# A change to a kernel

A Trainium2 kernel in Tile. Each change is traced through the code before it is run; then its result is given, and at the end why.

## The inputs

From the reference program:

~~~python
D_MODEL = 1024
BATCH = 1
SEQ = 256
DEPTH = 2
N_HEADS = 16
HEAD_DIM = 64
N_KV_HEADS = 4
ROT_DIM = HEAD_DIM // 4
ROPE_THETA = 500000.0
MOBA_BLOCK = 256
MOBA_TOPK = 3
MOBA_QCHUNK = 32
WINDOW = 128
D_FF = 2816
CONV_W = 3
N_A = DEPTH // 2
N_B = DEPTH - N_A
EPS = 1e-6
NEG = -1e30
DEPTH_2 = 1
CHUNK = 64
A_HEADS = 8
A_DK = 128
A_DV = 256
CONV_W_2 = 4
B_HEADS = 4
B_DK = 256
B_DV = 512
ROPE_BASE = 10000.0
D_FF_2 = 4 * D_MODEL
A_QK = A_HEADS * A_DK
A_V = A_HEADS * A_DV
B_QK = B_HEADS * B_DK
B_V = B_HEADS * B_DV
IN_SIZES = (A_QK, A_QK, A_V, A_V, A_HEADS, A_HEADS, B_QK, B_QK, B_V, B_V, D_MODEL, D_MODEL)
D_IN = sum(IN_SIZES)
_drawn_inputs = setup_inputs
def setup_inputs(seed=0):
    out = dict(first_inputs(seed))
    for name, value in second_inputs(seed + 1).items():
        if name != "x":
            out[name + "_2"] = value
    return out
def setup_inputs(seed=0):
    import zlib
    import numpy as np
    out = dict(_drawn_inputs(seed))
    spreads = {}
    factors = {'attn_norm': 8.0, 'kv_norm': 8.0, 'sinks_b': 46.691, 'ffn_norm': 2.977, 'conv_b': 5.948}
    for name, (base, spread) in spreads.items():
        noise = np.random.default_rng([zlib.crc32(name.encode()), seed]).standard_normal(out[name].shape)
        drawn = base * np.exp(spread * noise) if base else spread * noise
        out[name] = __import__('jax').numpy.asarray(drawn.astype(out[name].dtype))
    for name, factor in factors.items():
        out[name] = (out[name] * factor).astype(out[name].dtype)
    return out
~~~

## The kernel

This version passes the check below. Parts that the changes do not touch are left out, as marked.

~~~python
from contextlib import ExitStack
import numpy as np
import concourse.bass as bass
import concourse.tile as tile
from concourse import mybir
from concourse._compat import with_exitstack
F32 = mybir.dt.float32
F32R = mybir.dt.float32r
BF = mybir.dt.bfloat16
I32 = mybir.dt.int32
U8 = mybir.dt.uint8
AF = mybir.ActivationFunctionType
OP = mybir.AluOpType
def pause(n):
    for _ in range(n):
        yield
T = 256
D = 1024
EPS = 1e-6
LEVELS = 5
LA = 3
HB = 6
RAW = 4
N_RN = (0, 1, 1, 5)
N_SY = (0, 6, 4, 4, 3)
N_STAT = (0, 3, 5, 2, 5)
N_AD0 = (4, 0, 0, 0, 0, 0, 0, 2)
N_AD1 = (3, 2, 1, 3, 0, 0, 2, 0)
N_CONV4 = (0, 1, 2, 2)
N_M1 = (1, 1, 2, 3)
MAGIC = 12582912.0
GAP_X, GAP_W = 112, 112
SWAP = list(range(8, 16)) + list(range(8)) + list(range(16, 32))
QB_HEADS = [(p, 4 + p) for p in range(4)] + [(8 + p, 12 + p) for p in range(4)]
PRM = [("g_attn0", 8), ("g_attn1", 8), ("g_kv", 8), ("g_ffn0", 8), ("g_ffn1", 8), ("g_fin", 8),
       ("g_mixpre", 8), ("g_mixpost", 8), ("g_mlppre", 8),
       ("cw0", 132), ("cw1", 132), ("cb0", 44), ("cb1", 44), ("conv_a", 128),
       ("norm_a", 2), ("norm_b", 16), ("a_log", 8), ("dt_bias", 8), ("sinks", 16),
       ("invf", 1), ("sgn", 1)]
CST = [("ident", 128), ("le", 128), ("gt", 128), ("decw", 4 * 256), ("cosb", 256), ("sinb", 256)]
def offsets(spec):
    out, o = {}, 0
    for n, w in spec:
        out[n] = (o, o + w)
        o += w
    return out, o
PRM_O, PRM_N = offsets(PRM)
CST_O, CST_N = offsets(CST)
PRM_A = PRM_O["cw0"][0]
CST_A = CST_O["decw"][0]
@with_exitstack
def body(ctx: ExitStack, tc: tile.TileContext, a):
    nc = tc.nc
    V, S, PE, G = nc.vector, nc.scalar, nc.tensor, nc.gpsimd
    ctx.enter_context(tc.manual_schedule())
    one = ctx.enter_context(tc.tile_pool(name="one", bufs=1))
    wk = ctx.enter_context(tc.tile_pool(name="wk", bufs=2))
    ps = ctx.enter_context(tc.tile_pool(name="ps", bufs=1, space=bass.MemoryType.PSUM))
    def T1(shape, dt=F32, name=None):
        return one.tile(shape, dt, name=name)
    def TW(shape, tag, bufs=2, dt=F32):
        return wk.tile(shape, dt, name=tag, tag=tag, bufs=bufs)
    side = {"n": 0, "dbusy": False}
    taken = {"w": [], "s": [], "d": []}
    BANKS = {"w": 2, "s": 2, "d": 4}
    def PT(tag="side"):
        if tag == "side":
            age = {t: taken[t][-BANKS[t]] if len(taken[t]) >= BANKS[t] else 0 for t in "sd"}
            tag = "s" if side["dbusy"] or deferred or age["s"] <= age["d"] else "d"
        side["n"] += 1
        taken[tag].append(side["n"])
        return ps.tile([128, 512], F32, name="ps_" + tag, tag=tag, bufs=BANKS[tag])
    xT = T1([128, 8, T], name="xT")
    T1([128, GAP_X], name="gap")
    TW([128, GAP_W], "gap", 1)
    XH, XL = T1([128, 8, T], F32R, "XH"), T1([128, 8, T], F32R, "XL")
    OH, OL = T1([128, 16, T], F32R, "OH"), T1([128, 16, T], F32R, "OL")
    REG = T1([128, 4096], name="REG")
    prm, cst = T1([128, PRM_N], name="prm"), T1([128, CST_N], name="cst")
    lvl = T1([128, LEVELS, 32], U8, "lvl")
    def P_(n, i=None):
        lo, hi = PRM_O[n]
        return prm[:, lo:hi] if i is None else prm[:, lo + i:lo + i + 1]
    def C_(n):
        lo, hi = CST_O[n]
        return cst[:, lo:hi]
    nc.scalar.dma_start(prm[:, :PRM_A], a["prm"][:, :PRM_A])
    def load_x(b):
        nc.sync.dma_start(xT[:, 2 * b:2 * b + 2], a["x"][:, 2 * b:2 * b + 2])
    load_x(0)
    ident = C_("ident")
    ones = T1([128, 1], name="ones")
    V.memset(ones, 1.0)
    warm = T1([128, 1], name="warm")
    S.copy(warm, ones)
    mhalf = T1([128, 16], name="mhalf")
    V.memset(mhalf, -0.5)
    half = T1([128, 2], name="half")
    V.memset(half, 0.5)
    EPS2 = T1([128, 2], name="EPS2")
    V.memset(EPS2, EPS)
    def bc(ap, n):
        return ap[:, None, :].to_broadcast([ap.shape[0], n, ap.shape[1]])
    def v2(t):
        return t.rearrange("p (a b) -> p a b", a=2)
    def mm(out, lhsT, rhs, start, stop):
        PE.matmul(out, lhsT, rhs, start=start, stop=stop, skip_group_check=True)
    def cp(eng, out, in_, scale=None):
        if eng == "S":
            S.activation(out, in_, AF.Copy, scale=scale) if scale is not None else S.copy(out, in_)
        elif scale is None:
            V.tensor_copy(out, in_)
        else:
            V.tensor_scalar(out, in_, scale, None, op0=OP.mult)
    def tr(out, in_):
        PE.transpose(out, in_, ident)
    chunks, pieces, halves = [], [], []
    raws = {}
    parts = {}
    state = {"dma": 0, "hi": 0, "lo": 0, "part": 0}
    where, last_of = {}, []
    deferred = []
    class Chunk:
        def __init__(self, src, cols, npieces, mm, pre=None, post=None):
            self.src, self.cols, self.np, self.mm = src, cols, npieces, mm
            self.pre, self.post = pre, post or {}
            self.bank = None
            self.g = min(2, npieces)
    def add(ck):
        ck.i = len(chunks)
        chunks.append(ck)
        return ck
    def order():
        for ck in chunks:
            pieces.extend((ck, s) for s in range(ck.np))
            halves.extend((ck, s) for s in range(0, ck.np, ck.g))
        where.update({(ck.i, s + j): n for n, (ck, s) in enumerate(halves) for j in range(ck.g)})
        last_of.extend([0] * len(halves))
        for i, (ck, s) in enumerate(pieces):
            last_of[where[ck.i, s]] = i
    def emit_dma(n):
        ck, s = halves[n]
        w = ck.cols // ck.np * ck.g
        raws[n] = TW([128, 1024], "raw", RAW)
        c = s * ck.cols // ck.np
        nc.sync.dma_start(raws[n][:, :w], ck.src[:, c:c + w])
    def emit_hi(n):
        ck, s = halves[n]
        w = ck.cols // ck.np * ck.g
        hi = TW([128, 1024], "hi", LA + 1, F32R)
        S.activation(hi[:, :w], raws[n][:, :w], AF.Copy)
        parts[n] = [hi, w]
    def emit_lo(n, c):
        hi, w = parts[n][:2]
        if c == 0:
            parts[n].append(TW([128, 1024], "lo", LA + 1, F32R))
        lo = parts[n][2]
        c = slice(c, min(c + 512, w))
        V.tensor_tensor(lo[:, c], raws[n][:, c], hi[:, c].bitcast(F32), op=OP.subtract)
        if c.stop < w:
            return c.stop
        raws.pop(n)
        parts[n] = (hi, lo)
        return 0
    def load_w():
        emit_dma(state["dma"])
        state["dma"] += 1
    def ahead(i):
        while state["dma"] < len(halves) and state["dma"] < state["lo"] + RAW:
            load_w()
        done = False
        if state["lo"] < state["hi"]:
            state["part"] = emit_lo(state["lo"], state["part"])
            done = True
            if state["part"]:
                return True
            state["lo"] += 1
        if state["hi"] < len(halves) and (state["hi"] < LA + 1 or last_of[state["hi"] - LA - 1] < i):
            emit_hi(state["hi"])
            state["hi"] += 1
            done = True
        return done
    def weights(i, ck, s):
        n = where[ck.i, s]
        while state["lo"] < n or state["lo"] == n and state["part"] <= s % ck.g * 512:
            assert ahead(i - 1)
        hi, lo = parts[n][0], parts[n][-1]
        w = ck.cols // ck.np
        c = slice(s % ck.g * w, s % ck.g * w + w)
        if last_of[n] == i:
            del parts[n]
        return hi[:, c], lo[:, c]
    active, running, used = [], [], {}
    def start(gen):
        active.append(gen)
        return gen
    def step(gen):
        running.append(gen)
        try:
            next(gen)
        except StopIteration:
            active.remove(gen)
        running.pop()
    def others():
        for g in list(active):
            if g in active and g not in running:
                step(g)
    def drain(gen):
        while gen in active:
            step(gen)
    RING = {"y": 2, "qk": 3, "qn": 2, "v": 4, "zg": 4, "DD": 2, "nLT": 2, "AT": 2, "z": 1}
    def hold(shape, tag):
        while used.get(tag, 0) >= RING[tag]:
            others()
        used[tag] = used.get(tag, 0) + 1
        if tag == "z":
            return REG[:, 3072:4096].rearrange("p (h t c) -> p h t c", h=2, t=2)
        return TW(shape, tag, RING[tag])
    def free(*tags):
        for t in tags:
            used[t] -= 1
    def wbank(more=0):
        if len(deferred) + more >= 6:
            drain(cur["stat"])
            late()
        return PT("w" if len(deferred) + more < 2 else "d")
    def waiting():
        return cur["stat"] in active or cur.get("kv") in active
    def late(n=99):
        while deferred and n:
            deferred.pop(0)()
            n -= 1
    def wpost(post):
        def f(bank):
            if waiting():
                deferred.append(lambda: post(bank))
            else:
                late()
                post(bank)
        return f
    def drain_all():
        while active:
            others()
    def products(todo, xl_last=False):
        for j in (0, 2, 1) if xl_last else (0, 1, 2):
            for o, a0, a1, b0, b1, first, last in todo:
                mm(o, *((a0, b0), (a0, b1), (a1, b0))[j], first and j == 0, last and j == 2)
    def W_chunk(src, xs, post, pre=None, bank=None):
        def m(ck, s, hi, lo):
            xh, xl = xs
            if s == 0:
                ck.bank = PT(bank) if bank else wbank()
            todo = []
            for kk in range(2):
                k = 2 * s + kk
                for f in range(2):
                    c = slice(kk * 256 + f * 128, kk * 256 + f * 128 + 128)
                    todo.append((ck.bank[:, f * T:(f + 1) * T], hi[:, c], lo[:, c], xh[:, k], xl[:, k], k == 0 and f == 0, k == 7))
            products(todo, s == 0 and 0)
        return add(Chunk(src, 2048, 4, m, pre, {3: lambda ck: wpost(post)(ck.bank)}))
    def X_chunk(src, xs, post, pre=None):
        def m(ck, s, hi, lo):
            xh, xl = xs
            if s == 0:
                ck.bank = wbank()
            todo = []
            for kk in range(2):
                k = 2 * s + kk
                for t in range(2):
                    c = slice(kk * T, kk * T + T)
                    tt = slice(t * 128, t * 128 + 128)
                    todo.append((ck.bank[:, t * T:(t + 1) * T], xh[:, k, tt], xl[:, k, tt], hi[:, c], lo[:, c], k == 0 and t == 0, k == 7))
            products(todo, True)
        return add(Chunk(src, 2048, 4, m, pre, {3: lambda ck: wpost(post)(ck.bank)}))
    def N_chunk(src, xs, n, post):
        def m(ck, s, hi, lo):
            xh, xl = xs
            ck.bank = PT("d")
            o = ck.bank[:n, :T]
            for k in range(8):
                c = slice(k * n, k * n + n)
                mm(o, hi[:, c], xh[:, k], k == 0, False)
                mm(o, hi[:, c], xl[:, k], False, False)
                mm(o, lo[:, c], xh[:, k], False, k == 7)
        return add(Chunk(src, 8 * n, 1, m, None, {0: lambda ck: wpost(post)(ck.bank)}))
    class DGroup:
        pass
    def D_chunk(grp, src, c, n, ops, post=None, pre=None, done=None):
        def m(ck, s, hi, lo):
            if c == 0:
                if s == 0:
                    if deferred:
                        drain(cur["stat"])
                        late()
                    grp.banks = [None] * 4
                    side["dbusy"] = True
                grp.banks[s] = PT("d")
            todo = []
            for kk in range(2):
                for f in range(2):
                    w = slice(kk * 256 + f * 128, kk * 256 + f * 128 + 128)
                    todo.append((grp.banks[s][:, f * T:(f + 1) * T], hi[:, w], lo[:, w], *ops(2 * c + kk),
                                 c == 0 and kk == 0 and f == 0, c == n - 1 and kk == 1))
            products(todo)
        p = {}
        def dpost(s):
            if s == 3:
                side["dbusy"] = False
            post(s, grp.banks[s])
        if c == n - 1:
            for s in range(4):
                p[s] = (lambda s: lambda ck: dpost(s))(s)
        elif done is not None:
            p[3] = lambda ck: done(c)
        return add(Chunk(src, 2048, 4, m, pre, p))
    def D_tail(grp, src, n, ops, post, pre=None):
        for j in range(2):
            def m(ck, s, hi, lo, j=j):
                bank = grp.banks[2 * j + s // 2]
                todo = []
                for kk in range(2):
                    for f in range(2):
                        w = slice(kk * 256 + f * 128, kk * 256 + f * 128 + 128)
                        todo.append((bank[:, f * T:(f + 1) * T], hi[:, w], lo[:, w],
                                     *ops(2 * (n - 2) + 2 * (s % 2) + kk), False, s % 2 == 1 and kk == 1))
                products(todo)
            def dpost(b):
                if b == 3:
                    side["dbusy"] = False
                post(b, grp.banks[b])
            add(Chunk(src[j], 2048, 4, m, pre if j == 0 else None,
                      {1: lambda ck, j=j: dpost(2 * j), 3: lambda ck, j=j: dpost(2 * j + 1)}))
    def W_pair(src, xs, posts):
        xh, xl = xs
        banks = []
        def mk(j):
            def m(ck, s, hi, lo):
                k = 4 * j + s
                if k == 0:
                    banks.extend([wbank(), wbank(1)])
                todo = []
                for g in range(2):
                    for f in range(2):
                        c = slice(g * 256 + f * 128, g * 256 + f * 128 + 128)
                        todo.append((banks[g][:, f * T:(f + 1) * T], hi[:, c], lo[:, c], xh[:, k], xl[:, k],
                                     k == 0 and f == 0, k == 7))
                products(todo, k == 0)
            return m
        def done(ck):
            for g in range(2):
                wpost(posts[g])(banks[g])
        add(Chunk(src[0], 2048, 4, mk(0)))
        add(Chunk(src[1], 2048, 4, mk(1), None, {3: done}))
    def X_pair(src, xs, posts):
        xh, xl = xs
        banks = []
        def mk(j):
            def m(ck, s, hi, lo):
                k = 4 * j + s
                if k == 0:
                    banks.extend([wbank(), wbank(1)])
                todo = []
                for t in range(2):
                    tt = slice(t * 128, t * 128 + 128)
                    todo.append((banks[t], xh[:, k, tt], xl[:, k, tt], hi, lo, k == 0, k == 7))
                products(todo, True)
            return m
        def done(ck):
            for t in range(2):
                wpost(posts[t])(banks[t])
        add(Chunk(src[0], 2048, 4, mk(0)))
        add(Chunk(src[1], 2048, 4, mk(1), None, {3: done}))
    def slots(t):
        return OH[:, t % 16], OL[:, t % 16]
    def split_gain(k, g, hi, lo):
        S.activation(hi, xT[:, k], AF.Copy, scale=g)
        V.scalar_tensor_tensor(lo, xT[:, k], g, hi.bitcast(F32), op0=OP.mult, op1=OP.subtract)
    def split(src, hi, lo):
        S.activation(hi, src, AF.Copy)
        yield
        V.tensor_tensor(lo, src, hi.bitcast(F32), op=OP.subtract)
    class Norm:
        def __init__(self, tag="nacc"):
            self.acc, self.tag = None, tag
        def room(self, b):
            if b == 0:
                self.acc = TW([128, 512], self.tag, RING.get(self.tag, 1))
                return self.acc
            return TW([128, 512], "sq")
        def feed(self, b, sq):
            if b in (1, 2):
                V.tensor_tensor(self.acc, self.acc, sq, op=OP.add)
            if b == 2:
                V.tensor_tensor(self.acc[:, :T], self.acc[:, :T], self.acc[:, T:], op=OP.add)
            self.sq = sq
        def sums(self, out):
            sum_ch(out, [self.acc[:, :T], self.sq[:, :T], self.sq[:, T:]])
    def sum_ch(out, parts):
        for t in range(2):
            for j in range(0, 128, 32):
                for i, x in enumerate(parts):
                    c = t * 128 + j
                    mm(out[j:j + 32, t:t + 1], x[:, c:c + 32], ones, i == 0, i == len(parts) - 1)
    def square(src, sq=None):
        if sq is None:
            sq = TW([128, 512], "sq")
        S.activation(sq, src, AF.Square)
        return sq
    def rows(tok, n, bank):
        for t in range(n):
            tr(bank[:, t * 128:t * 128 + 128], tok[:, t:t + 1].to_broadcast([128, 128]))
    RB = T1([128, T], name="RB")
    RTOK = T1([128, 2], name="RTOK")
    def renorm():
        xn = {}
        def lo(k):
            V.tensor_tensor(XL[:, k:k + 2], xn[k], XH[:, k:k + 2].bitcast(F32), op=OP.subtract)
            free("qn")
        for k in range(0, 8, 2):
            yield from pause(N_RN[k // 2])
            xn[k] = hold([128, 2, T], "qn")
            V.tensor_tensor(xn[k], TG[:, k:k + 2], bc(RB, 2), op=OP.mult)
            S.activation(XH[:, k:k + 2], xn[k], AF.Copy)
            if k:
                lo(k - 2)
        lo(6)
    def stat(norm):
        ni[0] += 1
        n = ni[0]
        yield from pause(N_SY[n])
        p = PT("s")
        norm.sums(p)
        m = TW([128, 2], "tok2", 4)
        V.tensor_scalar(m, p[:, :2], 1.0 / D, EPS, op0=OP.mult, op1=OP.add)
        G.tensor_tensor(RTOK, m, mhalf[:, :2], op=OP.pow)
        yield from pause(N_STAT[n])
        p = PT("s")
        rows(RTOK, 2, p)
        S.copy(RB, p[:, :T])
    cur = {}
    ni = [0]
    CT, ST = T1([128, T], name="CT"), T1([128, T], name="ST")
    CR, SR = T1([128, T], name="CR"), T1([128, T], name="SR")
    def angles():
        posi, kq, pf, ang = SR.bitcast(I32), CR, CT, ST
        yield from pause(4)
        c1 = 6.28125
        c2 = float(np.float32(np.round((2 * np.pi - c1) * 2 ** 20) / 2 ** 20))
        c3 = float(np.float32(2 * np.pi - c1 - c2))
        pi = float(np.float32(3.1415925))
        V.tensor_copy(pf, posi)
        V.tensor_scalar(ang, pf, P_("invf"), None, op0=OP.mult)
        yield from pause(4)
        V.tensor_scalar(kq, ang, float(np.float32(0.15915494309189535)), MAGIC, op0=OP.mult, op1=OP.add)
        V.tensor_scalar(kq, kq, MAGIC, None, op0=OP.subtract)
        yield from pause(4)
        for c in (c1, c2, c3):
            V.scalar_tensor_tensor(ang, kq, -c, ang, op0=OP.mult, op1=OP.add)
        V.tensor_scalar(ang, ang, -pi, pi, op0=OP.max, op1=OP.min)
        V.scalar_tensor_tensor(pf, ang, -1.0, ang, op0=OP.mult, op1=OP.max)
        V.tensor_scalar(pf, pf, -1.0, float(np.float32(np.pi / 2)), op0=OP.mult, op1=OP.add)
        yield from pause(3)
        S.activation(CT, pf, AF.Sin)
        S.activation(ST, ang, AF.Sin)
        yield from pause(3)
        V.tensor_scalar(ST, ST, P_("sgn"), None, op0=OP.mult)
        masks2()
    def rope_rows():
        V.tensor_tensor(CR, CT, RB, op=OP.mult)
        V.tensor_tensor(SR, ST, RB, op=OP.mult)
    def rope(bank, out, C, S_):
        sw, t1 = TW([128, 512], "u"), TW([128, 512], "y")
        V.stream_shuffle(sw, bank, mask=SWAP)
        V.tensor_tensor(v2(t1), v2(bank), bc(C, 2), op=OP.mult)
        V.tensor_tensor(v2(sw), v2(sw), bc(S_, 2), op=OP.mult)
        V.tensor_tensor(out, v2(t1), v2(sw), op=OP.add)
    MF, MW = T1([128, 256], BF, "MF"), T1([128, 256], BF, "MW")
    identb = T1([128, 128], BF, "identb")
    maskB = MW[:, 0:128]
    def masks2():
        t = TW([128, T], "e")
        V.tensor_tensor(t[:, :128], C_("le"), ident, op=OP.subtract)
        V.memset(MF[:, :128], 0.0)
        for m in (MF, MW):
            V.tensor_scalar(m[:, 128:], t[:, :128], -1e30, None, op0=OP.mult)
        V.tensor_tensor(t[:, 128:], C_("gt"), ident, op=OP.add)
        V.tensor_scalar(maskB, t[:, 128:], -1e30, None, op0=OP.mult)
        V.tensor_copy(identb, ident)
        for o in BLOCKS:
            V.tensor_copy(ident32[o], ident[o, o])
        for t in FULL:
            G.memset(t[0], 0.0)
            G.memset(t[1], 0.0)
    def attend(q, k, v, slot, window=False, sink=None, delay=0, done=False):
        yield from pause(delay + 1)
        mx = TW([128, 4], "mx", 4)
        nm = TW([128, 4], "nm", 4)
        sums = TW([128, 4], "sums", 4)
        e = [TW([128, 384], "h", HB) for _ in range(2)]
        qbs = ((0, slice(0, 128), MW[:, 128:256]), (1, slice(128, 384), MW if window else MF))
        for h in range(2):
            r = slice(64 * h, 64 * h + 64)
            b = PT()
            mm(b[:, 0:128], q[r, 0:128], k[r, 0:128], True, False)
            mm(b[:, 128:384], q[r, 128:256], k[r, 0:256], True, False)
            for qb, c, m in qbs:
                i = 2 * h + qb
                V.tensor_tensor_reduce(e[h][:, c], b[:, c], m, 0.125, -3e38 if sink is None else P_("sinks", sink + h),
                                       op0=OP.add, op1=OP.max, accum_out=mx[:, i:i + 1])
        if done:
            free("qk")
        V.tensor_scalar(nm, mx, -1.0, None, op0=OP.mult)
        for h in range(2):
            for qb, c, _ in qbs:
                i = 2 * h + qb
                S.activation(e[h][:, c], e[h][:, c], AF.Exp, bias=nm[:, i:i + 1], accum_out=sums[:, i:i + 1])
        if sink is not None:
            es = TW([128, 4], "es", 4)
            for h in range(2):
                S.activation(es[:, 2 * h:2 * h + 2], nm[:, 2 * h:2 * h + 2], AF.Exp,
                             bias=P_("sinks", sink + h))
        yield from pause(2)
        if sink is not None:
            V.tensor_tensor(sums, sums, es, op=OP.add)
        ri = TW([128, 4], "ri", 4)
        V.reciprocal(ri, sums)
        for h in range(2):
            for qb, c in ((0, slice(0, 128)), (1, slice(128, 384))):
                i = 2 * h + qb
                cp("V", e[h][:, c], e[h][:, c], ri[:, i:i + 1])
        yield from pause(1)
        pT = [TW([128, 384], "h", HB) for _ in range(2)]
        for h in range(2):
            b = PT()
            for i in range(3):
                tr(b[:, i * 128:i * 128 + 128], e[h][:, i * 128:i * 128 + 128])
            cp("S", pT[h], b[:, :384])
        yield from pause(1)
        b = PT()
        for h in range(2):
            o = slice(64 * h, 64 * h + 64)
            mm(b[o, 0:256], v(0, h), pT[h][:, 0:256], True, False)
            mm(b[o, 128:256], v(1, h), pT[h][:, 256:384], False, True)
        o = TW([128, T], "e")
        cp("S", o, b[:, :T])
        yield from split(o, *slots(slot))
    VA = REG[:, 0:2048].rearrange("p (t c) -> p t c", t=2)
    xs0 = (XH, XL)
    xsR = (OH[:, 8:16], OL[:, 8:16])
    TG = REG[:, 2048:4096].rearrange("p (k t) -> p k t", k=8)
    fed = {}
    def feed_x(b, g, xs, norm, norm2=None, g2=None, first=False):
        s = slice(2 * b, 2 * b + 2)
        for k in (2 * b, 2 * b + 1):
            cp("V" if first else "V", TG[:, k], xT[:, k], g[:, k:k + 1])
        S.activation(xs[0][:, s], TG[:, s], AF.Copy)
        if not first:
            sq = square(xT[:, s], norm.room(b))
        if norm2:
            sq2 = norm2.room(b)
            for i in range(2):
                S.activation(sq2[:, i * T:i * T + T], xT[:, 2 * b + i], AF.Square, scale=g2[:, 2 * b + i:2 * b + i + 1])
        if first:
            yield
        else:
            yield from pause(3)
        V.tensor_tensor(xs[1][:, s], TG[:, s], xs[0][:, s].bitcast(F32), op=OP.subtract)
        if first:
            yield
            sq = square(xT[:, s], norm.room(b))
        norm.feed(b, sq)
        if norm2:
            norm2.feed(b, sq2)
    def feed(b, *p, **kw):
        fed[b] = start(feed_x(b, *p, **kw))
        step(fed[b])
    def start_stat(norm):
        cur["stat"] = start(stat(norm))
    n0 = Norm()
    def v0_pair(t):
        return lambda bank: cp("S", VA[:, t, 0:512], bank, RTOK[:, t:t + 1])
    def v0_post(c):
        def f(bank):
            for t in range(2):
                S.activation(VA[:, t, c * 256:c * 256 + 256], bank[:, t * T:t * T + T], AF.Copy,
                             scale=RTOK[:, t:t + 1])
        return f
    att = {}
    def qk0_post(j):
        def f(bank):
            if j == 0:
                drain(cur["ang"])
                rope_rows()
            qk = hold([128, 2, T], "qk")
            rope(bank, qk, CR, SR)
            att[j] = start(attend(qk[:, 0], qk[:, 1],
                                  lambda t, h: VA[:, t, j * 128 + h * 64:j * 128 + h * 64 + 64],
                                  j, delay=N_AD0[j], done=True))
        return f
    X_pair(a["wv0p"], xsR, [v0_pair(t) for t in range(2)])
    for c in range(2, 4):
        X_chunk(a["wv0"][c - 2], xsR, v0_post(c))
    for j in range(8):
        W_chunk(a["wqk0"][j], xsR, qk0_post(j))
    def resid(norm, s, bank, gain):
        V.tensor_tensor(xT[:, 2 * s:2 * s + 2], xT[:, 2 * s:2 * s + 2], v2(bank), op=OP.add)
        feed(s, P_(gain), xsR, norm)
        if s == 3:
            start_stat(norm)
    def o_post(norm, gain):
        return lambda s, bank: resid(norm, s, bank, gain)
    def need(*js):
        def f():
            for j in js:
                while j not in att:
                    others()
                drain(att[j])
        return f
    g0 = DGroup()
    nf0 = Norm()
    for c in range(2):
        D_chunk(g0, a["wo0"][c], c, 4, slots, None, need(2 * c, 2 * c + 1))
    D_tail(g0, a["wo0t"], 4, slots, o_post(nf0, "g_ffn0"), need(4, 5, 6, 7))
    def evac(u, bank, raw):
        if raw:
            V.tensor_tensor(u, v2(bank), bc(RB, 2), op=OP.mult)
        else:
            cp("S", u, v2(bank))
    def tables():
        lvli = REG[:, 0:LEVELS * 32].bitcast(I32)
        nc.scalar.dma_start(lvli, a["lvl"])
        nc.scalar.dma_start(cst[:, CST_A:], a["cst"][:, CST_A:])
        def cast():
            yield from pause(40)
            V.tensor_copy(lvl.rearrange("p a b -> p (a b)"), lvli)
        start(cast())
    def ffn(l, dpost):
        cw, cb = "cw%d" % l, "cb%d" % l
        tasks = {}
        def act(j, bank):
            u = TW([128, 2, T], "u")
            y = hold([128, 2, T], "y")
            evac(u, bank, True)
            for i in range(2):
                t = j + 22 * i
                S.activation(y[:, i], u[:, i], AF.Identity, bias=P_(cb, t), scale=P_(cw, 3 * t + 2))
            yield from pause(2)
            for s in (1, 2):
                for i in range(2):
                    V.scalar_tensor_tensor(y[:, i, s:], u[:, i, :T - s], P_(cw, 3 * (j + 22 * i) + 2 - s),
                                           y[:, i, s:], op0=OP.mult, op1=OP.add)
            sg = TW([128, T], "e")
            S.activation(sg, y[:, 0], AF.Silu)
            yield from pause(2)
            V.tensor_tensor(sg, sg, y[:, 1], op=OP.mult)
            free("y")
            yield from split(sg, *slots(j % 8))
        def post(j):
            def f(bank):
                tasks[j] = start(act(j, bank))
                step(tasks[j])
            return f
        def pre(c):
            def f():
                drain(tasks[2 * c])
                drain(tasks[2 * c + 1])
            return f
        grp = DGroup()
        def dchunk(c):
            D_chunk(grp, a["wd%d" % l][c], c, 11, lambda t: slots(t % 8), None, pre(c))
        W_pair(a["wu%dp" % l], xsR, [post(0), post(1)])
        if l == 0:
            chunks[-2].pre = tables
        for j in range(2, 22):
            W_chunk(a["wu%d" % l][j - 2], xsR, post(j))
            if j % 2 == 1 and j >= 5:
                dchunk((j - 5) // 2)
        def last():
            pre(9)()
            pre(10)()
        D_tail(grp, a["wd%dt" % l], 11, lambda t: slots(t % 8), dpost, last)
    n1 = Norm()
    def ffn0_post(s, bank):
        def second():
            yield from ()
            for k in range(8):
                split_gain(k, P_("g_kv", k), XH[:, k], XL[:, k])
        resid(n1, s, bank, "g_attn1")
        if s == 3:
            cur["kv"] = start(second())
    ffn(0, ffn0_post)
    KB, VB = [REG[:, 2048 + 512 * i:2560 + 512 * i].rearrange("p (a t) -> p a t", a=2) for i in range(2)]
    def k1_post(bank):
        rope(bank, KB, CR, SR)
    def v1_post(bank):
        for t in range(2):
            cp("V", VB[:, t], bank[:, t * T:t * T + T], RTOK[:, t:t + 1])
    def q1_task(c, bank):
        q = hold([128, 2, T], "qk")
        rope(bank, q, CR, SR)
        while not kready:
            yield
        for i in range(2):
            p = 2 * c + i
            kt = p // 4
            att[p] = start(attend(q[:, i], KB[:, kt],
                                  (lambda kt: lambda t, h: VB[:, t, (2 * kt + h) * 64:(2 * kt + h) * 64 + 64])(kt),
                                  p, True, 2 * p, N_AD1[p], i == 1))
    kready = []
    def q1_post(c):
        def f(bank):
            if c == 0:
                rope_rows()
            step(start(q1_task(c, bank)))
        return f
    def kv1_post(bank):
        k1_post(bank)
        kready.append(1)
    W_pair(a["wq1p"], xsR, [q1_post(c) for c in range(2)])
    W_chunk(a["wk1"][0], xs0, kv1_post)
    X_chunk(a["wv1"][0], xs0, v1_post)
    for c in range(2, 4):
# ... lines 723 to 728 left out
    GF = T1([128, 8], name="GF")
# ... lines 730 to 750 left out
    def resid2(s, bank):
        if s == 0:
            V.tensor_tensor(GF, P_("g_fin"), P_("g_mixpre"), op=OP.mult)
        V.tensor_tensor(xT[:, 2 * s:2 * s + 2], xT[:, 2 * s:2 * s + 2], v2(bank), op=OP.add)
        feed(s, GF, xsR, na, nb, P_("g_fin"))
        if s == 3:
            cur["stat"] = start(stat2())
    ffn(1, resid2)
    DEC = REG[:, 0:8 * 384].rearrange("p (h c) -> p h c", h=8)
    BETA, NBETA = T1([128, 2, 8], name="BETA"), T1([128, 2, 8], name="NBETA")
    GG = T1([128, 2, 8], name="GG")
    x1done = {}
    def x1_task():
        for k in range(8):
            yield from pause(12)
            V.scalar_tensor_tensor(xT[:, k], xT[:, k], P_("g_fin", k), RB1, op0=OP.mult, op1=OP.mult)
# ... lines 767 to 803 left out
        def spread(h):
            gx = TW([128, 2, 128], "e")
            for t in range(2):
                V.tensor_scalar(gx[:, t], C_("le"), GG[:, t, h:h + 1], None, op0=OP.mult)
            return gx
# ... lines 809 to 824 left out
    def bda_post(bank):
        cur["dec"] = start(decay_task(bank))
    def conv4(src, u, y, base):
        for i in range(2):
            cp("S", y[:, i], src[:, i], P_("conv_a", 4 * base[i] + 3))
        for s in range(1, 4):
            yield from pause(N_CONV4[s])
            for i in range(2):
                V.scalar_tensor_tensor(y[:, i, s:], u[:, i, :T - s], P_("conv_a", 4 * base[i] + 3 - s),
                                       y[:, i, s:], op0=OP.mult, op1=OP.add)
    vt, sz, delta, knorm = {}, {}, {}, {}
    def conv_silu(bank, base, out, raw):
        u = TW([128, 2, T], "u")
        y = hold([128, 2, T], "y")
        evac(u, bank, raw)
        yield from conv4(u if raw else v2(bank), u, y, base)
        yield from pause(2)
        while "dec" not in cur or cur["dec"] in active:
            yield
        S.activation(out, y, AF.Silu)
        free("y")
    def v_task(h, bank):
        va = hold([128, 2, T], "qk")
        yield from conv_silu(bank, (16 + 2 * h, 17 + 2 * h), va, h == 0)
        yield from pause(2)
        while h not in knorm:
            yield
        p = PT()
# ... lines 853 to 860 left out
    BLOCKS = [slice(o, o + 32) for o in range(0, 128, 32)]
    FULL = [(T1([128, 4, 128], name="DT%d" % i), T1([64, 4, 64], name="DF%d" % i)) for i in range(2)]
# ... lines 863 to 866 left out
    def delta_task(h, bank):
# ... lines 868 to 871 left out
        if i == 0:
            P = pairs[h // 2] = Pair()
# ... lines 874 to 878 left out
        P = pairs[h // 2]
# ... lines 880 to 883 left out
        for x, out, b in ((k, P.nLT[:, i], nbk), (q, P.AT[:, i], bk)):
            p = PT()
            mm(p[:, 0:256], k[:, 0:128], x, True, True)
            mm(p[:, 256:384], k[:, 128:256], x[:, 128:256], True, True)
            if x is k:
                dg = TW([128, 256], "e").rearrange("p (t c) -> p t c", t=2)
                for t in range(2):
# ... lines 891 to 899 left out
            V.scalar_tensor_tensor(out[:, 256:384], p[:, 256:384], b[:, 1:2], DEC[:, h, 256:384],
                                   op0=OP.mult, op1=OP.mult)
            if x is k:
                for o in BLOCKS:
                    V.copy_predicated(P.DD[o, 1, 2 * i:2 * i + 2], bc(lvl[o, 0], 2), nd[o, :, o])
# ... lines 905 to 909 left out
    def pair_task(n, P):
# ... lines 911 to 917 left out
        def nd(g):
            return nLT[:, g // 2, 256 * (g % 2):256 * (g % 2) + 128]
        for s in range(1, 7):
# ... lines 921 to 924 left out
            X = TW([128, 4, 64], "X")
# ... lines 926 to 964 left out
            else:
                for g in range(4):
                    mm(pv[0:64, g], X[64:128, g], DT[64:128, g, 64:128], True, True)
                V.tensor_copy(DT[0:64, :, 64:128], pv[0:64])
        while any(h not in vt for h in heads):
            yield
        v = [vt.pop(h) for h in heads]
        z = hold([128, 2, 2, 256], "z")
        yield
# ... lines 974 to 989 left out
        free("v", "v", "DD", "nLT")
        while any(h not in sz for h in heads):
            yield
        zg, sqs = [sz.pop(h) for h in heads], []
        for i in range(2):
            yield
# ... lines 996 to 1018 left out
        for i in range(2):
            V.tensor_tensor(zg[i], zg[i], bc(p[:, i * T:i * T + T], 2), op=OP.mult)
        for i, h in enumerate(heads):
            yield
            yield from split(zg[i], OH[:, 2 * h:2 * h + 2], OL[:, 2 * h:2 * h + 2])
            free("zg")
    def z_post(h):
        def f(bank):
            drain(cur["dec"])
            z = hold([128, 2, T], "zg")
            S.activation(z, v2(bank), AF.Silu)
            sz[h] = z
        return f
    def qka_post(h):
        def f(bank):
            delta[h] = start(delta_task(h, bank))
            step(delta[h])
        return f
    def va_post(h):
        def f(bank):
            step(start(v_task(h, bank)))
        return f
    vbt = {}
    def vb0_post(t):
        def f(bank):
            for c in range(2):
                if t == 0:
                    vbt[0, c] = hold([128, 2, 256], "v")
                cp("S", vbt[0, c][:, t], bank[:, c * 256:c * 256 + 256], RTM[:, t:t + 1])
        return f
# ... lines 1049 to 1062 left out
    GA = REG[:, 0:2048].rearrange("p (k t) -> p k t", k=8)
    GB = REG[:, 2048:4096].rearrange("p (k t) -> p k t", k=8)
    def gate_post(dst, c, pre=None):
        def f(bank):
            if pre:
                pre()
            S.activation(dst[:, 2 * c:2 * c + 2], v2(bank), AF.Sigmoid)
        return f
    szb, ret, qkr = {}, {}, {}
    dadone = [0]
    def rotary(bank, out):
        A, B = TW([128, 2, T], "u"), TW([128, 2, T], "y")
        V.tensor_tensor(A, v2(bank), bc(C_("cosb"), 2), op=OP.mult)
        V.tensor_tensor(B, v2(bank), bc(C_("sinb"), 2), op=OP.mult)
        V.tensor_tensor(out[:, 0], A[:, 0], B[:, 1], op=OP.subtract)
        V.tensor_tensor(out[:, 1], A[:, 1], B[:, 0], op=OP.add)
    def ret_task(h):
        q, k = qkr.pop((h, 0)), qkr.pop((h, 1))
        yield from pause(4)
        p = PT()
# ... lines 1083 to 1086 left out
        free("qn", "qn")
        sT = TW([128, 384], "h", HB)
        dw = C_("decw")[:, h * T:h * T + T]
        V.tensor_tensor(sT[:, :T], p[:, :T], dw, op=OP.mult)
        V.tensor_tensor(sT[:, T:], p[:, T:384], dw[:, :128], op=OP.mult)
        while h not in szb or len(szb[h]) < 2 or (h, 1) not in vbt:
            yield
        sqs = []
# ... lines 1095 to 1127 left out
    def qkb_post(h, i):
        def f(bank):
            o = hold([128, 2, T], "qn")
            rotary(bank, o)
            qkr[h, i] = o
            if h == 3 and i == 0:
                cur["x1"] = start(x1_task())
            if i == 1:
                ret[h] = start(ret_task(h))
        return f
    def vb_post(h, c):
        def f(bank):
            v = hold([128, 2, 256], "v")
            for t in range(2):
                cp("V", v[:, t], bank[:, t * T:t * T + T])
            vbt[h, c] = v
        return f
    def gb_post(h, c):
        def f(bank):
            z = hold([128, 2, T], "zg")
            S.activation(z, v2(bank), AF.Silu)
            szb.setdefault(h, []).append(z)
        return f
    def da_post(s, bank):
        V.tensor_tensor(GA[:, 2 * s:2 * s + 2], GA[:, 2 * s:2 * s + 2], v2(bank), op=OP.mult)
        dadone[0] = 8
    def da_done(c):
        dadone[0] = c + 1
    ga_ = DGroup()
    da = [0]
    def da_chunk():
        c = da[0]
        da[0] += 1
        def pre():
            for h in (range(8) if c == 0 else (c,)):
                drain(delta[h])
        D_chunk(ga_, a["wbra"][c], c, 8, slots, da_post, pre, da_done)
    for h in range(4):
        for i in range(2):
            W_chunk(a["wqkb"][2 * h + i], xs0, qkb_post(h, i))
        if h > 0 and da[0] < 8:
            da_chunk()
        for c in range(2 if h else 0):
            X_chunk(a["wvb"][2 * h + c - 2], xs0, vb_post(h, c))
        if h > 0 and da[0] < 8:
            da_chunk()
        for c in range(2):
            W_chunk(a["wgb"][2 * h + c], xs0, gb_post(h, c))
        if h > 0 and da[0] < 8:
            da_chunk()
        if h == 0:
# ... lines 1179 to 1184 left out
    def db_post(s, bank):
        t = TW([128, 2, T], "y")
        V.tensor_tensor(t, GB[:, 2 * s:2 * s + 2], v2(bank), op=OP.mult)
        V.tensor_tensor(t, t, GA[:, 2 * s:2 * s + 2], op=OP.add)
        mixes[s] = start(split(t, XH[:, 2 * s:2 * s + 2], XL[:, 2 * s:2 * s + 2]))
        step(mixes[s])
# ... lines 1191 to 1193 left out
    def xslots(t):
        return XH[:, t], XL[:, t]
    YG = REG[:, 0:2048].rearrange("p (k t) -> p k t", k=8)
# ... lines 1197 to 1200 left out
    def mix_post(s, bank):
        sq = square(bank, nmix.room(s))
        for i in range(2):
            cp("S", YG[:, 2 * s + i], bank[:, i * T:i * T + T], P_("g_mixpost", 2 * s + i))
        nmix.feed(s, sq)
        ygg[s] = hold([128, 2, 256], "v")
        for i in range(2):
            cp("V", ygg[s][:, i], YG[:, 2 * s + i], P_("g_mlppre", 2 * s + i))
        if s == 3:
            mix_fin()
    def x1g_task():
        for k in range(8):
            yield
            cp("S", X1G[:, k], xT[:, k], P_("g_mlppre", k))
    xtok, ytok = {}, {}
    def to_tok(src, s, banks):
        for t in range(2):
            for i in range(2):
                c = (2 * s + i) % 4 * 128
                tr(banks[t][:, c:c + 128], src[:, 2 * s + i, t * 128:t * 128 + 128])
    def x_tok(h):
        banks = [PT("s") for _ in range(2)]
        to_tok(xT, 2 * h, banks)
        to_tok(xT, 2 * h + 1, banks)
        for t in range(2):
            xtok[t, h] = hold([128, 2, T], "zg").rearrange("p a b -> p (a b)")
            cp("S", xtok[t, h], banks[t])
    def y_tok(h):
        banks = [PT("d") for _ in range(2)]
        to_tok(YG, 2 * h, banks)
        to_tok(YG, 2 * h + 1, banks)
        for t in range(2):
            ytok[t, h] = banks[t]
    def mix_fin():
        drain(cur["x1g"])
        side["dbusy"] = True
        y_tok(0)
        p = PT("s")
# ... lines 1239 to 1245 left out
        R = p[:, :T]
        def lo(k, n):
            y = ygg[k // 2][:, k % 2:k % 2 + n]
            V.tensor_tensor(XL[:, k:k + n], y, XH[:, k:k + n].bitcast(F32), op=OP.subtract)
            if (k + n) % 2 == 0:
                free("v")
# ... lines 1252 to 1262 left out
    GR = REG[:, 2048:3072]
    YO = REG[:, 0:2048].rearrange("p (t c) -> p t c", t=2)
    def res_task():
# ... lines 1266 to 1268 left out
        for h in range(2):
            for t in range(2):
                V.scalar_tensor_tensor(xtok[t, h], ytok[t, h], RM[:, t:t + 1], xtok[t, h], op0=OP.mult, op1=OP.add)
                S.activation(TW([128, 512], "sq"), xtok[t, h], AF.Square, accum_out=sums[:, h, t:t + 1])
        side["dbusy"] = False
        yield from pause(3)
        V.tensor_tensor(E1, sums[:, 0], sums[:, 1], op=OP.add)
# ... lines 1276 to 1278 left out
    def wout_pre(c):
        def f():
            drain(mixes[c])
            if c == 0:
                drain(cur["x1"])
                cur["x1g"] = start(x1g_task())
            x_tok(c)
        return f
# ... lines 1287 to 1290 left out
    def m_act(j, bank):
        t = TW([128, 2, T], "y")
        S.activation(t, v2(bank), AF.Relu)
        yield
        S.activation(t, t, AF.Square)
        s = slice((2 * j) % 16, (2 * j) % 16 + 2)
        yield from split(t, OH[:, s], OL[:, s])
    def m_post(j):
        def f(bank):
            mtask[j] = start(m_act(j, bank))
            step(mtask[j])
        return f
# ... lines 1303 to 1305 left out
    def y_mm(k, h, ts, hi, lo):
        xh, xl = slots(k)
        todo = []
        for t in ts:
            tt = slice(t * 128, t * 128 + 128)
            todo.append((yb[t, h], xh[:, tt], xl[:, tt], hi, lo, k == 0, k == 31))
        products(todo, True)
    def y_post(t, h):
# ... lines 1314 to 1320 left out
        if h:
            for g in range(2):
                c = slice(512 * g, 512 * g + 512)
                n = 2 if t and g else 1
                for j in range(n):
                    cc = slice(c.start + j * 512 // n, c.start + (j + 1) * 512 // n)
# ... lines 1327 to 1329 left out
    def m_down(c):
        def m(ck, s, hi, lo):
            k, h = 2 * c + s // 2, s % 2
            if k == 0:
                side["dbusy"] = True
                for t in range(2):
                    yb[t, h] = PT("d")
            if c < 14:
                y_mm(k, h, (0, 1), hi, lo)
                return
            y_mm(k, h, (0,), hi, lo)
            tail.append((k, h, hi, lo))
        def post(ck):
            drain(cur["res"])
            for h in range(2):
                y_post(0, h)
            for h in range(2):
                for k, g, hi, lo in tail:
                    if g == h:
                        y_mm(k, h, (1,), hi, lo)
                y_post(1, h)
# ... lines 1351 to 1368 left out
    def more(n):
        for _ in range(n):
            ahead(-1)
# ... lines 1372 to 1382 left out
    nc.sync.dma_start(prm[:, PRM_A:], a["prm"][:, PRM_A:])
    for i, (ck, s) in enumerate(pieces):
        if s == 0 and ck.pre:
            ck.pre()
        hi, lo = weights(i, ck, s)
        ck.mm(ck, s, hi, lo)
        others()
        if s in ck.post:
            ck.post[s](ck)
        if deferred and not waiting():
            late()
        ahead(i)
# ... lines 1395 to 1397 left out
def pack(inp):
    f = np.float32
    def A(n):
        return np.asarray(inp[n])
    def wc(w, cols):
        return w[:, cols].reshape(8, 128, len(cols)).transpose(1, 0, 2).reshape(128, -1)
    def wset(w, collist):
        return np.ascontiguousarray(np.stack([wc(w, c) for c in collist]))
    def dset(w):
        n = w.shape[0] // 256
        return np.ascontiguousarray(
            w.reshape(n, 2, 128, 4, 256).transpose(0, 2, 3, 1, 4).reshape(n, 128, 2048))
    def pair(w, cols):
        return np.ascontiguousarray(w[:, cols].reshape(2, 4, 128, 512).transpose(0, 2, 1, 3).reshape(2, 128, 2048))
    def wsetp(name, w, collist):
        out[name + "p"] = pair(w, np.concatenate(collist[:2]))
        out[name] = wset(w, collist[2:])
    def dsett(name, w):
        out[name] = dset(w[:-512])
        out[name + "t"] = np.ascontiguousarray(
            w[-512:].reshape(4, 128, 2, 2, 256).transpose(2, 1, 3, 0, 4).reshape(2, 128, 2048))
# ... lines 1419 to 1464 left out
    def vec(v):
        return v.reshape(-1, 128).T
    def row(v):
        return np.broadcast_to(v[None], (128, v.shape[0]))
# ... lines 1469 to 1494 left out
    J, I = r(256)[:, None], r(256)[None, :]
# ... lines 1496 to 1514 left out
def build(nc, arrays):
    a = {k: nc.dram_tensor("in_" + k, v.shape, mybir.dt.from_np(v.dtype), kind="ExternalInput").ap()
         for k, v in arrays.items()}
    a["out"] = nc.dram_tensor("out_x", (2, 128, D), F32, kind="ExternalOutput").ap()
    with tile.TileContext(nc) as tc:
        body(tc, a)
def kernel(**inputs):
    import concourse.bacc as bacc
    from concourse.bass_utils import run_bass_kernel_spmd
    arrays = pack(inputs)
    nc = bacc.Bacc("TRN2", target_bir_lowering=False, num_devices=1, dynamic_dma_scratch_size=1024)
    build(nc, arrays)
    r = run_bass_kernel_spmd(nc, [{"in_" + k: v for k, v in arrays.items()}], core_ids=[0])
    y = r.results[0]["out_x"]
    return y.reshape(1, T, D)
~~~

## The check

Each version is built for the chip and then run in the instruction-level simulator with its race detector on. The run must end, and the outputs must be finite and agree with the reference within bounds. A version can fail by a data race, a semaphore race, a deadlock, NaN or inf, wrong values, a read of memory that it has not written, or a refusal by the build. The simulator fills memory that was never written with NaN and refuses most reads of bytes that still belong to an earlier tile. Tile gives a tile its slot at its first write; tiles of one tag take their slots in the order in which the code first writes them, while other ready work may be reordered; a deadlock over slots is found when the kernel is built.

## Change 1, to the kernel above

~~~diff
--- before.py
+++ after.py
@@ -23,9 +23,9 @@
 RAW = 4
 N_RN = (0, 1, 1, 5)
 N_SY = (0, 6, 4, 4, 3)
-N_STAT = (0, 3, 5, 2, 5)
+N_STAT = (0, 3, 8, 2, 5)
 N_AD0 = (4, 0, 0, 0, 0, 0, 0, 2)
-N_AD1 = (3, 2, 1, 3, 0, 0, 2, 0)
+N_AD1 = (1, 2, 3, 4, 0, 2, 0, 2)
 N_CONV4 = (0, 1, 2, 2)
 N_M1 = (1, 1, 2, 3)
 MAGIC = 12582912.0
@@ -223,10 +223,15 @@
         if len(deferred) + more >= 6:
             drain(cur["stat"])
             late()
+        if hot and not deferred:
+            hot.pop()
+            return PT("d")
         return PT("w" if len(deferred) + more < 2 else "d")
+    hot = []
     def waiting():
         return cur["stat"] in active or cur.get("kv") in active
     def late(n=99):
+        hot[:] = [0, 0] if len(deferred) > 1 and not side["dbusy"] else []
         while deferred and n:
             deferred.pop(0)()
             n -= 1
@@ -397,8 +402,8 @@
             sum_ch(out, [self.acc[:, :T], self.sq[:, :T], self.sq[:, T:]])
     def sum_ch(out, parts):
         for t in range(2):
-            for j in range(0, 128, 32):
-                for i, x in enumerate(parts):
+            for i, x in enumerate(parts):
+                for j in range(0, 128, 32):
                     c = t * 128 + j
                     mm(out[j:j + 32, t:t + 1], x[:, c:c + 32], ones, i == 0, i == len(parts) - 1)
     def square(src, sq=None):
@@ -519,7 +524,7 @@
             for h in range(2):
                 S.activation(es[:, 2 * h:2 * h + 2], nm[:, 2 * h:2 * h + 2], AF.Exp,
                              bias=P_("sinks", sink + h))
-        yield from pause(2)
+        yield from pause(2 if sink is None else 3)
         if sink is not None:
             V.tensor_tensor(sums, sums, es, op=OP.add)
         ri = TW([128, 4], "ri", 4)
~~~

### Trace

**Step 1. The diff, hunk by hunk.**
- `N_STAT[2]` 5→8: more pauses inside the second `stat`, which is the one for `nf0`.
- `N_AD1` becomes `(1, 2, 3, 4, 0, 2, 0, 2)`: start delays of the layer 1 `attend` tasks. It shifts use of tags "h", "qk", "e" and the side PSUM banks.
- `wbank`, `hot`, `late`: up to two weight chunks may take tag "d" (4 banks).
- `sum_ch`: loops `i` and `j` swapped; PSUM bits of one bank, columns 0 and 1.
- `attend`: a task with a sink pauses 3 instead of 2 between exp and normalisation. Tag "h", `HB = 6`.

**Step 2. `sum_ch`.** Does interleaving open groups lose partial sums? For t=0, i=0 the four matmuls with start write partitions 0:32, 32:64, 64:96 and 96:128; then i=1 adds in the same four places, and i=2 last. The Trainium skill's PSUM page says that a starting matmul clears bits over the bank times only the 32-partition quadrants it writes. Each j is its own quadrant, so j=32 with start leaves quadrant 0's bits set. At t=1 the start clears column 0's bits, but the column 0 data are complete and stay. This closes on `out[j:j + 32, t:t + 1]`.

**Step 3. `N_STAT[2] = 8`.** `stat` yields 4 times, runs the sums at step 5, and ends at step 13. The `W_pair` of ffn 0 takes pieces 1-8 with two "w" banks; its two posts are deferred. Chunk j=2 (pieces 9-12) sees two deferred and takes "d"; its post makes three. Chunk j=3 takes "d" at piece 13, then `others()` ends `stat`, and `late()` runs three posts. Four banks are open, under the limit of six. The first D chunk comes at piece 25, long after.

**Step 4. `hot`.** Could a hot token survive into a D group and ask for a fifth "d" bank while `grp.banks` holds four? At piece 13, `late()` sets `hot = [0, 0]`. The next call is the post of j=3 at piece 16: `wpost` finds nothing waiting and calls `late()` with an empty list, so `hot[:] = []`. In ffn 1 `stat` takes 3+5+1 = 9 steps; hot is set at piece 9 and cleared at piece 12. In layer 1 `stat` ends at step 7, before the pair's posts at piece 8, so nothing is deferred. The name `hot` is bound before any call, since the chunks only run in the main loop. For the printed groups, the line `hot[:] = [0, 0] if ... else []` in the following post closes it. `stat2` is left out, so its timing is not judged.

**Step 5. Start of the layer 1 attends.** `W_pair(a["wq1p"])` posts both q tasks; both rope and then loop on `while not kready: yield`. `kv1_post` sets `kready`. In the next `others()` pass task 0 creates att0 and att1, and task 1 creates att2 and att3. The snapshot `list(active)` excludes them, so they first step in the following pass, all together, always in the order 0, 1, 2, 3. Any extra `others()` call moves all four equally.

**Step 6. Step counts.** `pause(delay + 1)` puts the scores at step delay+2. The sink is `2 * p`, so never None; `pause(3)` puts the scaling 3 later, transposes 4 later, PV 5 later.
- att0 (delay 1): scores 3, scale 6, transposes 7, PV 8.
- att1 (2): 4, 7, 8, 9.
- att2 (3): 5, 8, 9, 10.
- att3 (4): 6, 9, 10, 11.

Is `VB` written before att0's PV? Passes follow pieces: att creation at piece 13, so PV is at piece 21, and `v1_post` is at piece 16. That closes. "qk" is held twice, below its ring of 3, and att1 and att3 free it at steps 4 and 6, before the later q chunks.

**Step 7. Tag "h", six slots, first writes in code order.**
- Step 3: att0 e = tiles 0, 1. Step 4: att1 e = 2, 3. Step 5: att2 e = 4, 5. All six slots are in use.
- Step 6: att0 scales on VectorE, then att3's score reduction writes tiles 6, 7. They need 0 and 1, last read by att0's transposes at step 7.
- Step 7: att0's transposes, then `cp("S", pT[h], ...)` writes tiles 8, 9.

Do tiles 6 and 7 stall for ever? VectorE waits, but att0's scaling precedes the reduction there, and PE can reach att0's transposes. With six side banks in turn they take the banks of att1's scores, already read. Tiles 0 and 1 go free and 6, 7 get them. No cycle here.

**Step 8. Tiles 8 and 9.** Live at that point: 2, 3 (att1 e), 4, 5 (att2 e), 6, 7 (att3 e). Tile 8, att0's `pT[0]`, needs one of them. The earliest release is att1's e, by `tr(b[:, i * 128:...], e[h][...])` at step 8. att2's come at step 9 and att3's at step 10.

What does PE run in step 8? The pass visits att0 first: `mm(b[o, 0:256], v(0, h), pT[h][:, 0:256], True, False)`, which reads tile 8. Only then does att1 emit its transposes. So:
- PE's PV of att0 waits for ScalarE's copy into tile 8;
- that copy waits for a slot, released by att1's transposes;
- those transposes sit behind att0's PV on PE, whose matmuls the skill's TensorE page says stay in program order.

This is a closed cycle.

**Step 9. Cross-check against the old constants.** Old delays 3, 2, 1, 3 with `pause(2)` gave scores at 5, 4, 3, 5. Order of e: att2 0, 1; att1 2, 3; att0 4, 5; att3 6, 7. att2's pT was tile 8, needing att1's e, whose transposes came at step 7; att2's PV was also at step 7. There att1 precedes att2 in the pass, so the transposes were queued first and the wait resolved. The next pair also works: att1's pT (10, 11) needed att0's e, transposed at step 8 by att0, ahead of att1's PV. The new ascending delays reverse exactly this order, and the longer pause admits att3's e before att0's transposes. So the count agrees with the passing constants and the finding stands.

**Step 10. Could reordering rescue it?** `manual_schedule()` is entered, so PE order is taken as the code's. No other "h" tile is free, since each of the six is read only in later steps. A builder that hoisted att1's transposes above att0's PV could escape; nothing printed makes it do so.

**Step 11. Weighing.** The `sum_ch` swap, the longer `stat` and the hot banks close on the printed code. The slot cycle over tag "h" in layer 1 follows from fixed lockstep counts and depends on no data. The forecast is a slot deadlock, found when the kernel is built.

Verdict before the run: it deadlocks (chance of passing: 8 in 100).

### Result

The version deadlocked.

~~~text
DeadlockException: Deadlock detected!
Tile h_4602 (needed by I-4608, InstTensorCopy from kernel.py::110) is waiting for a slot of tag 'h' (without tag= or offset=, a tile's tag is its name) of pool 'wk' (bufs=6); all of that tag's slots are held by h_4483, h_4484, h_4521, h_4522, h_4567, h_4568.
Tile raw_4829 (needed by I-4830, InstDMACopy from kernel.py::146) is waiting for a slot of tag 'raw' (without tag= or offset=, a tile's tag is its name) of pool 'wk' (bufs=4); all of that tag's slots are held by raw_4463, raw_4541, raw_4628, raw_4738.
If the tiles on a line above must be live at the same time, raise bufs= for their tag or give some of them another tag.
  line 1531, in kernel: build(nc, arrays)
  line 1524, in build: with tile.TileContext(nc) as tc:
~~~

## Trying a fix

Step 8 found it: `h_4602`, wanted by copy `I-4608`, is att0's `pT[0]`; the six holders are the e pairs of att1, att2 and att3. The trigger is `N_AD1`. A repair must keep att3's scores behind att0's PV, without enlarging `HB`.

~~~diff
--- before.py
+++ after.py
@@ -26,5 +26,5 @@
 N_STAT = (0, 3, 8, 2, 5)
 N_AD0 = (4, 0, 0, 0, 0, 0, 0, 2)
-N_AD1 = (1, 2, 3, 4, 0, 2, 0, 2)
+N_AD1 = (1, 2, 3, 6, 0, 2, 0, 2)
 N_CONV4 = (0, 1, 2, 2)
 N_M1 = (1, 1, 2, 3)
~~~

att3 scores at step 8, after att0's PV in that pass. At step 7 att0's `pT` takes its own e slots; at step 8 att3's e takes those the PV frees. Recounted through att7, no pass needs more than six. `qk` stays below three, and att3 ends before the second D chunk, if the left-out order resembles layer 0. Hot banks in the left-out `stat2` part were never reached and remain the main risk. Chance of passing: 80 in 100.

The patched version passed the check.

The run confirms that a later start for att3 removes the slot cycle; the patched version was not run on a chip. The patch cures the fault and gives up the change's delay of 4 and some overlap of att3 with att0. "A repair must keep att3's scores behind att0's PV" is too strong: `pause(2)` would queue att0's transposes before them. By the same count `N_AD1` is only half of the trigger: this cycle needs the new delays together with the longer pause. At step 8 att1's `pT` is written before att3's e, so which of the freed slots each takes is not fixed; only the count is. The recount through att7 and the remark on the D chunks rest on left-out lines. No hunk was tested alone.

## Why change 1 failed

Under `manual_schedule()`, which fixes each engine's order as the code's, a tile never gets its slot if every read that could free one is queued, on an in-order engine, behind an instruction that needs that tile. The in-order matmuls come from the Trainium skill's TensorE page; the slot rule is the check's. Before the change, delays 3, 2, 1, 3 put att2 first, while att1, which frees the slots, comes earlier in each pass.

On a chip. The build stops while the instructions are being ordered, so no program exists and nothing reaches a chip.

The trace in hindsight. The forecast was right. Step 8 decided it, and steps 5 to 7, which give the lockstep order and the slot count, hold. Step 9 is wrong about the second pair: under the old constants att2's PV at step 7 frees the slots of tiles 8 and 9, so att1's `pT` did not need att0's e. Its conclusion stands.

The result settles step 10's doubt: nothing hoisted att1's transposes. The patched version bears the cause out: moving only att3's delay, from 4 to 6, with `HB = 6` and the longer pause kept, let the build and the run pass.

Step 4 left `stat2` unjudged, as its lines are left out; with the patched version the check ran past it and named no second fault.

To carry over. When start delays or pauses of tasks sharing a tag's slots change, list the first writes step by step, and check that the read which frees a slot is not queued, on its in-order engine, behind an instruction that waits, directly or through other engines, for the tile due in that slot.
